# A change to a kernel

A Trainium2 kernel in Tile. Each change is traced through the code before it is run; then its result is given, and at the end why.

## The reference

~~~python
import jax, jax.numpy as jnp
from jax import lax
import numpy as np
D_MODEL = 2048
BATCH = 1
SEQ = 1024
DEPTH = 1
D_MIX = D_MODEL
D_A = D_MIX // 2
CHUNK = 128
A_GROUPS = 8
A_GROUP_W = D_A // A_GROUPS
D_B = D_MIX - D_A
HEAD_DIM = 64
N_Q_HEADS = D_B // HEAD_DIM
N_KV_HEADS = 4
Q_PER_KV = N_Q_HEADS // N_KV_HEADS
D_KV = N_KV_HEADS * HEAD_DIM
WINDOW = 128
BLOCK = WINDOW
ROPE_THETA = 10000.0
NORM_EPS = 1e-5
SPLIT_SIZES = (D_A, D_A, D_A, D_B, D_KV, D_KV, D_B)
D_IN = sum(SPLIT_SIZES)
kernel_name = "hymba_gmlp_swa_sink_adaln"
def rms_norm(x, g):
    xf = x.astype(jnp.float32)
    y = xf * lax.rsqrt(jnp.mean(xf * xf, axis=-1, keepdims=True) + NORM_EPS)
    return (y * g.astype(jnp.float32)).astype(x.dtype)
def layer_norm(x, g, b):
    xf = x.astype(jnp.float32)
    mu = jnp.mean(xf, axis=-1, keepdims=True)
    xc = xf - mu
    var = jnp.mean(xc * xc, axis=-1, keepdims=True)
    y = xc * lax.rsqrt(var + NORM_EPS)
    return (y * g.astype(jnp.float32) + b.astype(jnp.float32)).astype(x.dtype)
def modulate(h, shift, scale):
    return h * (1.0 + scale[:, None, :]) + shift[:, None, :]
def rope_tables(seq, dtype):
    inv_freq = ROPE_THETA ** (-jnp.arange(0, HEAD_DIM, 2, dtype=jnp.float32) / HEAD_DIM)
    ang = jnp.arange(seq, dtype=jnp.float32)[:, None] * inv_freq[None, :]
    return jnp.cos(ang).astype(dtype), jnp.sin(ang).astype(dtype)
def apply_rope(x, cos, sin):
    x1, x2 = jnp.split(x, 2, axis=-1)
    c = cos[None, :, None, :]
    s = sin[None, :, None, :]
    return jnp.concatenate([x1 * c - x2 * s, x2 * c + x1 * s], axis=-1)
def chunked_spatial_gating(u, v, ln_g, ln_b, w_s, b_s):
    bsz, seq, _ = v.shape
    n_chunks = seq // CHUNK
    v = layer_norm(v, ln_g, ln_b)
    vg = v.reshape(bsz, n_chunks, CHUNK, A_GROUPS, A_GROUP_W)
    w = w_s * jnp.tril(jnp.ones((CHUNK, CHUNK), w_s.dtype))[None]
    s = jnp.einsum('gts,bcsgd->bctgd', w, vg) + b_s.T[None, None, :, :, None]
    return u * s.reshape(bsz, seq, D_A)
def sliding_window_sink_attention(q, k, v, sinks):
    bsz, seq = q.shape[0], q.shape[1]
    nb = seq // BLOCK
    qb = q.reshape(bsz, nb, BLOCK, N_KV_HEADS, Q_PER_KV, HEAD_DIM)
    kb = k.reshape(bsz, nb, BLOCK, N_KV_HEADS, HEAD_DIM)
    vb = v.reshape(bsz, nb, BLOCK, N_KV_HEADS, HEAD_DIM)
    pad = ((0, 0), (1, 0), (0, 0), (0, 0), (0, 0))
    k_band = jnp.concatenate([jnp.pad(kb, pad)[:, :-1], kb], axis=2)
    v_band = jnp.concatenate([jnp.pad(vb, pad)[:, :-1], vb], axis=2)
    scale = HEAD_DIM ** -0.5
    scores = jnp.einsum('bnqkgd,bnjkd->bnkgqj', qb, k_band).astype(jnp.float32) * scale
    blk = jnp.arange(nb)[:, None]
    qpos = blk * BLOCK + jnp.arange(BLOCK)[None, :]
    kpos = (blk - 1) * BLOCK + jnp.arange(2 * BLOCK)[None, :]
    rel = qpos[:, :, None] - kpos[:, None, :]
    valid = (rel >= 0) & (rel < WINDOW) & (kpos[:, None, :] >= 0)
    scores = jnp.where(valid[None, :, None, None, :, :], scores, -jnp.inf)
    sink = sinks.astype(jnp.float32).reshape(N_KV_HEADS, Q_PER_KV)[None, None, :, :, None, None]
    m = jnp.maximum(jnp.max(scores, axis=-1, keepdims=True), sink)
    p = jnp.exp(scores - m)
    denom = jnp.sum(p, axis=-1, keepdims=True) + jnp.exp(sink - m)
    probs = (p / denom).astype(v.dtype)
    out = jnp.einsum('bnkgqj,bnjkd->bnqkgd', probs, v_band)
    return out.reshape(bsz, seq, N_Q_HEADS * HEAD_DIM)
def setup_inputs(seed: int = 0) -> dict:
    key = jax.random.key(seed)
    ks = jax.random.split(key, 16)
    f32 = jnp.float32
    ada_std = 0.2 * D_MODEL ** -0.5
    return {
        "x": jax.random.normal(ks[0], (BATCH, SEQ, D_MODEL), f32),
        "c": jax.random.normal(ks[1], (BATCH, D_MODEL), f32),
        "w_ada": jax.random.normal(ks[2], (DEPTH, D_MODEL, 3 * D_MODEL), f32) * ada_std,
        "b_ada": jax.random.normal(ks[3], (DEPTH, 3 * D_MODEL), f32) * 0.02,
        "norm_g": 1.0 + 0.02 * jax.random.normal(ks[4], (DEPTH, D_MODEL), f32),
        "w_in": jax.random.normal(ks[5], (DEPTH, D_MODEL, D_IN), f32) * D_MODEL ** -0.5,
        "ln_v_g": 1.0 + 0.02 * jax.random.normal(ks[6], (DEPTH, D_A), f32),
        "ln_v_b": 0.02 * jax.random.normal(ks[7], (DEPTH, D_A), f32),
        "w_spatial": jax.random.normal(ks[8], (DEPTH, A_GROUPS, CHUNK, CHUNK), f32) * (0.5 * CHUNK ** -0.5),
        "b_spatial": 1.0 + 0.02 * jax.random.normal(ks[9], (DEPTH, A_GROUPS, CHUNK), f32),
        "sinks": 0.5 * jax.random.normal(ks[10], (DEPTH, N_Q_HEADS), f32),
        "w_out": jax.random.normal(ks[11], (DEPTH, D_MIX, D_MODEL), f32) * D_MIX ** -0.5,
        "w_ada_final": jax.random.normal(ks[12], (D_MODEL, 2 * D_MODEL), f32) * ada_std,
        "b_ada_final": jax.random.normal(ks[13], (2 * D_MODEL,), f32) * 0.02,
        "final_norm_g": 1.0 + 0.02 * jax.random.normal(ks[14], (D_MODEL,), f32),
    }
def reference(x, c, w_ada, b_ada, norm_g, w_in, ln_v_g, ln_v_b, w_spatial, b_spatial,
              sinks, w_out, w_ada_final, b_ada_final, final_norm_g):
    bsz, seq, _ = x.shape
    c_act = jax.nn.silu(c)
    cos, sin = rope_tables(seq, x.dtype)
    offs = np.cumsum((0,) + SPLIT_SIZES)[:-1].tolist()[1:]
    for l in range(DEPTH):
        mod = c_act @ w_ada[l] + b_ada[l]
        shift, scale, gate = jnp.split(mod, 3, axis=-1)
        h = modulate(rms_norm(x, norm_g[l]), shift, scale)
        proj = h @ w_in[l]
        u_a, v_a, z_a, q, k, v, z_b = jnp.split(proj, offs, axis=-1)
        y_a = chunked_spatial_gating(u_a, v_a, ln_v_g[l], ln_v_b[l], w_spatial[l], b_spatial[l])
        q = apply_rope(q.reshape(bsz, seq, N_Q_HEADS, HEAD_DIM), cos, sin)
        k = apply_rope(k.reshape(bsz, seq, N_KV_HEADS, HEAD_DIM), cos, sin)
        v = v.reshape(bsz, seq, N_KV_HEADS, HEAD_DIM)
        y_b = sliding_window_sink_attention(q, k, v, sinks[l])
        y = jnp.concatenate([y_a * jax.nn.silu(z_a), y_b * jax.nn.silu(z_b)], axis=-1)
        x = x + gate[:, None, :] * (y @ w_out[l])
    mod_f = c_act @ w_ada_final + b_ada_final
    shift_f, scale_f = jnp.split(mod_f, 2, axis=-1)
    return modulate(rms_norm(x, final_norm_g), shift_f, scale_f)
_first_inputs = setup_inputs
def setup_inputs(seed=0):
    import zlib
    import numpy as np
    out = dict(_first_inputs(seed))
    spreads = {}
    factors = {'b_ada': 5.787,
     'norm_g': 8.0,
     'ln_v_g': 32.299,
     'ln_v_b': 33.233,
     'w_spatial': 2.975,
     'b_spatial': 32.889,
     'sinks': 64.0,
     'final_norm_g': 7.786,
     'b_ada_final': 2.701}
    for name, (base, spread) in spreads.items():
        noise = np.random.default_rng([zlib.crc32(name.encode()), seed]).standard_normal(out[name].shape)
        drawn = base * np.exp(spread * noise) if base else spread * noise
        out[name] = __import__('jax').numpy.asarray(drawn.astype(out[name].dtype))
    for name, factor in factors.items():
        out[name] = (out[name] * factor).astype(out[name].dtype)
    return out
_narrow_inputs = setup_inputs
def setup_inputs(seed=0):
    out = dict(_narrow_inputs(seed))
    wider = {'ln_v_g': 4.56, 'ln_v_b': 4.56, 'b_spatial': 4.57, 'sinks': 12.0, 'final_norm_g': 3.12}
    for name, times in wider.items():
        mean = out[name].mean()
        out[name] = (mean + times * (out[name] - mean)).astype(out[name].dtype)
    return out
_drawn_inputs = setup_inputs
def setup_inputs(seed=0):
    import zlib
    import numpy as np
    out = dict(_drawn_inputs(seed))
    spreads = {}
    factors = {}
    for name, (base, spread) in spreads.items():
        noise = np.random.default_rng([zlib.crc32(name.encode()), seed]).standard_normal(out[name].shape)
        drawn = base * np.exp(spread * noise) if base else spread * noise
        out[name] = __import__('jax').numpy.asarray(drawn.astype(out[name].dtype))
    for name, factor in factors.items():
        out[name] = (out[name] * factor).astype(out[name].dtype)
    return out
~~~

## The kernel

This version passes the check below.

~~~python
from collections import deque
from contextlib import ExitStack, nullcontext
import numpy as np
import concourse.bass as bass
import concourse.tile as tile
from concourse import mybir
from concourse._compat import with_exitstack
F32 = mybir.dt.float32
F32R = mybir.dt.float32r
AF = mybir.ActivationFunctionType
ALU = mybir.AluOpType
P = 128
D = 2048
S = 1024
HALF = 512
KT = D // P
EPS = 1e-5
NEG = -1e30
NF = 14
NR = 40
GROUPS = ["u0", "u1", "kv", "q0", "q1", "va0", "va1", "zb0", "zb1", "za0", "za1"]
GI = {g: i for i, g in enumerate(GROUPS)}
ADA = {"scale": 0, "shift": 1, "gate": 2, "scale_f": 3, "shift_f": 4}
C_G, C_B, C_FG, C_LG, C_LB, NCOL = 0, 16, 96, 112, 120, 128
def R(t):
    return t.bitcast(F32R)
@with_exitstack
def hybrid_layer(ctx: ExitStack, tc: tile.TileContext, A, out):
    nc = tc.nc
    sp, act, dve, pool, pe = nc.sync, nc.scalar, nc.vector, nc.gpsimd, nc.tensor
    sb = ctx.enter_context(tc.tile_pool(name="sb", bufs=1))
    psum = ctx.enter_context(tc.tile_pool(name="psum", bufs=1, space=bass.MemoryType.PSUM))
    dram = ctx.enter_context(tc.tile_pool(name="dram", bufs=1, space=bass.MemoryType.DRAM))
    def st(shape, name):
        return sb.tile(shape, F32, tag=name, name=name)
    smalls, turn = {}, {}
    def sm(w, tag, bufs=4, p=P):
        i = turn.get(tag, 0)
        turn[tag] = i + 1
        key = (tag, i % bufs)
        if key not in smalls:
            smalls[key] = st([p, w], f"{tag}_s{i}")
        return smalls[key]
    banks8 = {t: [psum.tile([P, 512], F32, tag=f"{t}{i}", name=f"{t}{i}") for i in range(4)] for t in ("mm", "att")}
    def four(tag):
        return banks8[tag]
    sc_bank, pt_bank, pv_bank = banks8["att"][:2], banks8["att"][2], banks8["att"][3]
    cols = st([P, NCOL], "cols")
    cb = st([P, D], "cb")
    ident = st([P, P], "ident")
    mask = [st([P, 256], f"mask{i}") for i in range(2)]
    ones = st([P, P], "ones")
    tril = st([P, P], "tril")
    snk = st([P, 16], "snk")
    nsnk = st([P, 16], "nsnk")
    mhalf = st([P, 4], "mhalf")
    scale_c = st([P, KT], "scale_c")
    shift_c = st([P, KT], "shift_c")
    gate_c = st([P, KT], "gate_c")
    scf_c = st([P, KT], "scf_c")
    shf_c = st([P, KT], "shf_c")
    corr = st([P, 16], "corr")
    corr2 = st([P, 8], "corr2")
    rx = [st([P, 4], f"rx{h}") for h in range(2)]
    ssx = st([P, 8], "ssx")
    w_raw = [st([P, 2, 512], f"wr{i}") for i in range(3)]
    w_hi = [st([P, 512], f"wh{i}") for i in range(3)]
    w_lo = [st([P, 512], f"wl{i}") for i in range(3)]
    ring = [st([P, 1024], f"ring{i}") for i in range(3)]
    K1 = [st([P, 640], f"k1_{j}") for j in range(4)]
    K2 = [st([P, 640], f"k2_{j}") for j in range(4)]
    V = [st([P, 4, P], f"v{j}") for j in range(5)]
    Y = [st([P, 2, 512], f"y{j}") for j in range(8)]
    F = [st([P, 512], f"t{i}") for i in range(NF)]
    free = deque(F)
    free_r = deque(st([P, 512], f"r{i}") for i in range(NR))
    cs, pring, tt, zz, misc = F[0:2], F[2:5], F[5:9], F[9:13], F[13]
    def al():
        return free.popleft()
    def fr(*ts):
        free.extend(ts)
    def alr():
        return free_r.popleft()
    def frr(*ts):
        free_r.extend(ts)
    rows_d = dram.tile([5, KT, P], F32, name="rows_d")
    raws = list(w_raw)
    nw = [0, 0]
    lo_pool = [False]
    ahead = [False]
    def boost():
        return tc.high_priority() if ahead[0] else nullcontext()
    def chunk(src):
        r = raws[nw[0] % len(raws)]
        nw[0] += 1
        with boost():
            sp.dma_start(out=r, in_=src)
        return r
    def split_w(r, kk, keep=None):
        i = nw[1] % 3
        nw[1] += 1
        with boost():
            if keep is not None:
                act.activation(R(keep[:, :256]), r[:, kk, 256:], AF.Copy)
                dve.tensor_tensor(R(keep[:, 256:512]), r[:, kk, 256:], keep[:, :256], op=ALU.subtract)
                act.activation(R(w_hi[i][:, :256]), r[:, kk, :256], AF.Copy)
                dve.tensor_tensor(R(w_lo[i][:, :256]), r[:, kk, :256], w_hi[i][:, :256], op=ALU.subtract)
                return R(w_hi[i]), R(w_lo[i])
            act.activation(R(w_hi[i]), r[:, kk, :], AF.Copy)
            (pool if lo_pool[0] else dve).tensor_tensor(R(w_lo[i]), r[:, kk, :], w_hi[i], op=ALU.subtract)
        return R(w_hi[i]), R(w_lo[i])
    nr = [0]
    rings = list(ring)
    def next_ring():
        i = nr[0]
        nr[0] += 1
        return rings[i % len(rings)]
    def mod_col(kind, kt, dst):
        acc = C_B + 16 * ADA[kind] + kt
        prev = cols[:, acc:acc + 1]
        for hf in range(2):
            t = next_ring()
            sp.dma_start(out=t, in_=A["ada"][ADA[kind], kt][:, hf * 1024:hf * 1024 + 1024])
            o = sm(1, "pc") if hf == 0 else dst
            dve.tensor_tensor_reduce(t, t, cb[:, hf * 1024:hf * 1024 + 1024], scale=1.0, scalar=prev,
                                     op0=ALU.mult, op1=ALU.add, accum_out=o)
            prev = o
            yield
    def x_stat(t):
        for hf in range(2):
            r = next_ring()
            sp.dma_start(out=r, in_=A["xn"][4 + t][:, hf * 1024:hf * 1024 + 1024])
            act.activation(r, r, AF.Square, accum_out=ssx[:, 2 * t + hf:2 * t + hf + 1])
            yield
    def rstd_cols(dst, ss, n):
        dve.tensor_scalar(ss, ss, 1.0 / n, EPS, op0=ALU.mult, op1=ALU.add)
        pool.tensor_tensor(dst, ss, mhalf[:, :dst.shape[1]], op=ALU.pow)
    def spread(cols_, b, dst, dg):
        for t in range(4):
            dve.tensor_scalar(dg[:, t * P:t * P + P], ident, cols_[:, t:t + 1], None, op0=ALU.mult)
        for t in range(4):
            pe.matmul(b[:, t * P:t * P + P], lhsT=ones, rhs=dg[:, t * P:t * P + P], start=True, stop=True)
        act.activation(dst, b, AF.Copy)
    def to_row(i, c):
        pe.transpose(pv_bank[:KT, :P], c, ident)
        t = sm(P, "row", bufs=1, p=KT)
        act.activation(t, pv_bank[:KT, :P], AF.Copy)
        sp.dma_start(out=rows_d[i], in_=t)
    def load_row(i, pc, t):
        src = rows_d[i].rearrange("k p -> (k p)")[pc * 512:pc * 512 + 512]
        sp.dma_start(out=t, in_=src.partition_broadcast(P))
        return t
    def mm3(o, lh, ll, rh, rl, first, last):
        pe.matmul(o, lhsT=lh, rhs=rh, start=first, stop=False)
        pe.matmul(o, lhsT=lh, rhs=rl, start=False, stop=False)
        pe.matmul(o, lhsT=ll, rhs=rh, start=False, stop=last)
    Hh, Hl = [None] * KT, [None] * KT
    def feature_major(ps, c, W, kt):
        w = slice(c * P, c * P + P)
        mm3(ps, W[0][:, w], W[1][:, w], R(Hh[kt]), R(Hl[kt]), kt == 0, kt == KT - 1)
    def token_major(ps, t, W, kt, w, opens=True, closes=True):
        tk = slice(t * P, t * P + P)
        mm3(ps, R(Hh[kt])[:, tk], R(Hl[kt])[:, tk], W[0][:, w], W[1][:, w], opens and kt == 0, closes and kt == KT - 1)
    def kt_step(g, banks, W, kt):
        if g == "kv":
            for c in range(2):
                feature_major(banks[c], c, W, kt)
            for t in range(4):
                token_major(banks[2 + t // 2][:, (t % 2) * 256:(t % 2) * 256 + 256], t, W, kt, slice(256, 512),
                            t % 2 == 0, t % 2 == 1)
        elif g in ("va0", "va1"):
            for t in range(4):
                token_major(banks[t], t, W, kt, slice(0, 512))
        else:
            for c in range(4):
                feature_major(banks[c], c, W, kt)
    bg = deque()
    def background(n):
        while n > 0 and bg:
            try:
                next(bg[0])
                n -= 1
            except StopIteration:
                bg.popleft()
    def project(gs, tags, per_kt=None, bgn=None, after_kt=None):
        banks = {g: four(t) for g, t in zip(gs, tags)}
        for pr in range(8):
            Ws = {}
            for kk in range(2):
                kt = 2 * pr + kk
                if per_kt is not None:
                    per_kt(kt)
                for g in gs:
                    if g not in Ws:
                        Ws[g] = chunk(A["win"][GI[g], pr])
                    kt_step(g, banks[g], split_w(Ws[g], kk), kt)
                if after_kt is not None:
                    after_kt(kt)
            if bgn:
                background(bgn[pr % len(bgn)])
        return banks
    def grab(dst, ps):
        with tc.high_priority():
            act.activation(dst, ps, AF.Copy)
    def rope(X1, X2, ta, tb, cos, sin):
        dve.tensor_tensor(ta, X1, cos, op=ALU.mult)
        pool.tensor_tensor(tb, X2, sin, op=ALU.mult)
        dve.tensor_tensor(ta, ta, tb, op=ALU.subtract)
        dve.tensor_tensor(tb, X1, sin, op=ALU.mult)
        pool.tensor_tensor(X2, X2, cos, op=ALU.mult)
        dve.tensor_tensor(X2, X2, tb, op=ALU.add)
        act.activation(R(X1), ta, AF.Copy)
        dve.tensor_tensor(R(ta), ta, X1, op=ALU.subtract)
        act.activation(R(tb), X2, AF.Copy)
        dve.tensor_tensor(R(X2), X2, tb, op=ALU.subtract)
        return X1, tb, ta, X2
    def k_stack(parts, j):
        h1, h2, l1, l2 = parts
        rs = slice(32 * j, 32 * j + 32)
        for k, (a, b) in ((K1[j], (h1, h2)), (K2[j], (l1, l2))):
            for r, s in enumerate((a, b, a, b)):
                sp.dma_start(out=k[32 * r:32 * r + 32, P:], in_=s[rs])
    def q_stack(parts, pair):
        Q = [alr() for _ in range(2)]
        for i in range(2):
            hh = 2 * pair + i
            for r, s in enumerate(parts):
                sp.dma_start(out=Q[i][32 * r:32 * r + 32], in_=s[32 * hh:32 * hh + 32])
        return Q
    def v_stage(ps):
        for t in range(4):
            src = ps[t // 2][:, (t % 2) * 256:(t % 2) * 256 + 256].rearrange("p (k d) -> p k d", k=4)
            v = V[1 + t]
            act.activation(R(v[:, :, 0:64]), src, AF.Copy)
            dve.tensor_tensor(R(v[:, :, 64:128]), src, v[:, :, 0:64], op=ALU.subtract)
    def attend(h, kv, pair, n, Q):
        h0 = 4 * kv + 2 * pair
        sps = sc_bank[turn.get("sc", 0) % 2]
        turn["sc"] = turn.get("sc", 0) + 1
        mk = mask[1 if (h == 0 and n == 0) else 0]
        p = pring[turn["sc"] % len(pring)]
        nm, d2, e2, r2 = sm(2, "nm"), sm(2, "d2"), sm(2, "e2"), sm(2, "r2")
        for i in range(2):
            o = sps[:, 256 * i:256 * i + 256]
            q = R(Q[i])[:, n * P:n * P + P]
            pe.matmul(o, lhsT=q, rhs=R(K1[kv])[:, n * P:n * P + 256], start=True, stop=False)
            pe.matmul(o, lhsT=q, rhs=R(K2[kv])[:, n * P:n * P + 256], start=False, stop=True)
            dve.tensor_tensor_reduce(p[:, 256 * i:256 * i + 256], o, mk, scale=-0.125, scalar=nsnk[:, h0 + i:h0 + i + 1],
                                     op0=ALU.add, op1=ALU.min, accum_out=nm[:, i:i + 1])
        dve.tensor_tensor(e2, snk[:, h0:h0 + 2], nm, op=ALU.add)
        for i in range(2):
            pi = p[:, 256 * i:256 * i + 256]
            act.activation(pi, pi, AF.Exp, bias=nm[:, i:i + 1], scale=-1.0, accum_out=d2[:, i:i + 1])
        act.activation(e2, e2, AF.Exp)
        dve.tensor_tensor(d2, d2, e2, op=ALU.add)
        dve.reciprocal(r2, d2)
        for i in range(2):
            pi = p[:, 256 * i:256 * i + 256]
            act.activation(pi, pi, AF.Copy, scale=r2[:, i:i + 1])
        pt, pv = pt_bank, pv_bank
        for j in range(2):
            for i in range(2):
                c = 256 * j + P * i
                pe.transpose(pt[:, c:c + P], p[:, 256 * i + P * j:256 * i + P * j + P], ident)
        ph, pl = alr(), alr()
        act.activation(R(ph), pt, AF.Copy)
        dve.tensor_tensor(R(pl), pt, ph, op=ALU.subtract)
        for j in range(2):
            v = R(V[n + j])[:, kv, :]
            pe.matmul(pv[:, :256], lhsT=v, rhs=R(ph)[:, 256 * j:256 * j + 256], start=j == 0, stop=False)
            pe.matmul(pv[:, :256], lhsT=v, rhs=R(pl)[:, 256 * j:256 * j + 256], start=False, stop=j == 1)
        frr(ph, pl)
        y = Y[4 + kv][:, pair, n * P:n * P + P]
        tmp = sm(P, "av", bufs=2)
        act.activation(tmp[:64], pv[64:, :P], AF.Copy)
        act.activation(tmp[64:], pv[:64, P:256], AF.Copy)
        dve.tensor_tensor(y[:64], pv[:64, :P], tmp[:64], op=ALU.add)
        dve.tensor_tensor(y[64:], pv[64:, P:256], tmp[64:], op=ALU.add)
    def pair_units(h, kv, pair, Q):
        for n in range(4):
            attend(h, kv, pair, n, Q)
        frr(*Q)
    def x_pair(kv):
        return Y[4 + kv][:, 0, :], Y[4 + kv][:, 1, :]
    def tpair(i):
        return tt[2 * (i % 2)], tt[2 * (i % 2) + 1]
    def attention(h, ps, kvs, kparts=None):
        a, b = kvs
        parts = rope(*x_pair(a), *tpair(a + 1), *cs)
        if kparts is not None:
            k_stack(kparts, 0)
        Q0, Q1 = q_stack(parts, 0), q_stack(parts, 1)
        if kparts is not None:
            for j in range(1, 4):
                k_stack(kparts, j)
        pair_units(h, a, 0, Q0)
        parts = rope(*x_pair(b), *tpair(b + 1), *cs)
        Q0 = q_stack(parts, 0)
        pair_units(h, a, 1, Q1)
        Q1 = q_stack(parts, 1)
        pair_units(h, b, 0, Q0)
        pair_units(h, b, 1, Q1)
    def prep_spatial():
        wsp, rg = next_ring(), next_ring()
        sp.dma_start(out=wsp.rearrange("p (g t) -> p g t", g=8), in_=A["wsT"])
        sp.dma_start(out=rg, in_=A["bs"].rearrange("g t -> (g t)").partition_broadcast(P))
        dve.tensor_tensor(wsp.rearrange("p (g t) -> p g t", g=8), wsp.rearrange("p (g t) -> p g t", g=8),
                          tril.unsqueeze(1).broadcast_to((P, 8, P)), op=ALU.mult)
        for q in range(2):
            b = sc_bank[q]
            for i in range(4):
                pe.matmul(b[:, i * P:i * P + P], lhsT=ones, rhs=wsp[:, (4 * q + i) * P:(4 * q + i + 1) * P], start=True, stop=True)
            for i in range(4):
                g = 4 * q + i
                ri = rg[:, g * P:g * P + P]
                dve.scalar_tensor_tensor(ri, b[:, i * P:i * P + P], cols[:, C_LB + g:C_LB + g + 1], ri, op0=ALU.mult, op1=ALU.add)
        return wsp, rg
    def gating(h):
        wsp, rg = prep_spatial()
        if h == 0:
            cr = [tt[3], misc]
            for i in range(2):
                load_row(4, i, cr[i])
        for t in range(4):
            va = [Y[t][:, i, :] for i in range(2)]
            if h == 0:
                for i in range(2):
                    dve.scalar_tensor_tensor(va[i], va[i], rx[0][:, t:t + 1], cr[i], op0=ALU.mult, op1=ALU.add)
            stt, mv, rs = sm(12, "bst"), sm(2, "mv"), sm(1, "rs")
            for i in range(2):
                dve.bn_stats(stt[:, 6 * i:6 * i + 6], va[i])
            dve.bn_aggr(mv, stt.rearrange("p (a b) -> p a b", a=2))
            dve.tensor_scalar(mv[:, 1:2], mv[:, 1:2], EPS, None, op0=ALU.add)
            pool.tensor_tensor(rs, mv[:, 1:2], mhalf[:, :1], op=ALU.pow)
            for i in range(2):
                dve.tensor_scalar(va[i], va[i], mv[:, 0:1], rs, op0=ALU.subtract, op1=ALU.mult)
        S_ = cs + pring[:3] + tt[:3]
        for g in range(8):
            b = banks8["att"][g % 4]
            for t in range(4):
                pe.matmul(b[:, t * P:t * P + P], lhsT=Y[t][:, g // 4, (g % 4) * P:(g % 4) * P + P],
                          rhs=wsp[:, g * P:g * P + P], start=True, stop=True)
            dve.scalar_tensor_tensor(S_[g].rearrange("p (a b) -> p a b", a=4), b.rearrange("p (a b) -> p a b", a=4),
                                     cols[:, C_LG + g:C_LG + g + 1],
                                     rg[:, g * P:g * P + P].unsqueeze(1).broadcast_to((P, 4, P)),
                                     op0=ALU.mult, op1=ALU.add)
        return S_
    def silu_gate(ps, base):
        for c in range(4):
            with tc.high_priority():
                act.activation(zz[c], ps[c], AF.Silu)
        for c in range(4):
            y = Y[base + c // 2][:, c % 2, :]
            dve.tensor_tensor(y, y, zz[c], op=ALU.mult)
    def u_gate(ps, base, s):
        for c in range(4):
            grab(Y[base + c // 2][:, c % 2, :], ps[c])
        for c in range(4):
            y = Y[base + c // 2][:, c % 2, :]
            dve.tensor_tensor(y, y, s[c], op=ALU.mult)
    def build_h(kt, x, rb):
        sh = shift_c[:, kt:kt + 1]
        dve.scalar_tensor_tensor(x, x, scale_c[:, kt:kt + 1], rb, op0=ALU.mult, op1=ALU.mult)
        act.activation(R(Hh[kt]), x, AF.Identity, bias=sh)
        dve.scalar_tensor_tensor(R(Hl[kt]), x, sh, Hh[kt], op0=ALU.add, op1=ALU.subtract)
    ORDER = [4, 5, 6, 7, 0, 1, 2, 3]
    def split_y(js):
        for j in js:
            for i in range(2):
                a, b = alr(), alr()
                act.activation(R(a), Y[j][:, i, :], AF.Copy)
                dve.tensor_tensor(R(b), Y[j][:, i, :], a, op=ALU.subtract)
                Hh[2 * j + i], Hl[2 * j + i] = a, b
    def out_evac(ps, t, c0, w, grow, ssq, k, am):
        s = al()
        x = Y[2 * t + c0 // 1024][:, (c0 // 512) % 2, c0 % 512:c0 % 512 + w]
        dve.tensor_tensor(s[:, :w], ps, grow, op=ALU.mult)
        dve.tensor_tensor(x, x, s[:, :w], op=ALU.add)
        act.activation(s[:, :w], x, AF.Square, accum_out=ssq[:, k:k + 1])
        if am is not None:
            dve.tensor_tensor(x, x, am, op=ALU.mult)
        fr(s)
    def y_mm(ps, f, t, Wh, Wl, first, last):
        tk = slice(t * P, t * P + P)
        mm3(ps, R(Hh[f])[:, tk], R(Hl[f])[:, tk], Wh, Wl, first, last)
    def out_phase(h, bgn):
        G = [load_row(0, c, al()) for c in range(4)]
        Am = [load_row(1, c, al()) for c in range(4)] if h else [None] * 4
        Bm = [load_row(2, c, al()) for c in range(4)] if h else [None] * 4
        for j in ORDER:
            t, hf = 4 * h + j // 2, j % 2
            sp.dma_start(out=Y[j], in_=A["xn"][t][:, hf * 1024:hf * 1024 + 1024])
        ssq = sm(20, "ssq", bufs=2)
        for c in range(4):
            if c == 3 and h:
                break
            bk = four("att" if c % 2 == 0 else "mm")
            for pr in range(8):
                raw = chunk(A["wout"][c, pr])
                for kk in range(2):
                    W = split_w(raw, kk)
                    f = 2 * ORDER[pr] + kk
                    for t in range(4):
                        y_mm(bk[t], f, t, W[0], W[1], pr == 0 and kk == 0, pr == 7 and kk == 1)
                    if c == 3:
                        frr(Hh[f], Hl[f])
                background(bgn[pr % len(bgn)])
            for t in range(4):
                out_evac(bk[t], t, 512 * c, 512, G[c], ssq, 5 * t + c, Am[c])
        if h == 0:
            fr(*G)
            for t in range(4):
                dve.memset(ssq[:, 5 * t + 4:5 * t + 5], 0.0)
            return ssq
        hold = [alr() for _ in range(8)] + [k[:, :512] for k in K1 + K2]
        bk = four("mm")
        for pr in range(8):
            raw = chunk(A["wout"][3, pr])
            for kk in range(2):
                W = split_w(raw, kk, hold[2 * pr + kk])
                f = 2 * ORDER[pr] + kk
                for t in range(4):
                    y_mm(bk[t][:, :256], f, t, W[0][:, :256], W[1][:, :256], pr == 0 and kk == 0, pr == 7 and kk == 1)
        for t in range(4):
            out_evac(bk[t][:, :256], t, 1536, 256, G[3][:, :256], ssq, 5 * t + 3, Am[3][:, :256])
        bk = four("att")
        for t in range(4):
            for i in range(KT):
                W = R(hold[i])
                y_mm(bk[t][:, :256], 2 * ORDER[i // 2] + i % 2, t, W[:, :256], W[:, 256:512], i == 0, i == KT - 1)
            out_evac(bk[t][:, :256], t, 1792, 256, G[3][:, 256:], ssq, 5 * t + 4, Am[3][:, 256:])
            finish(h, t, ssq, Bm)
    def finish(h, t, ssq, Bm):
        v, r = sm(1, "fv"), sm(1, "frs")
        dve.reduce_sum(v, ssq[:, 5 * t:5 * t + 5], axis=mybir.AxisListType.X)
        rstd_cols(r, v, D)
        for hf in range(2):
            for i in range(2):
                x = Y[2 * t + hf][:, i, :]
                dve.scalar_tensor_tensor(x, x, r, Bm[2 * hf + i], op0=ALU.mult, op1=ALU.add)
            sp.dma_start(out=out[4 * h + t][:, hf * 1024:hf * 1024 + 1024], in_=Y[2 * t + hf].rearrange("p a b -> p (a b)"))
    for q in range(2):
        w = slice(1024 * q, 1024 * q + 1024)
        sp.dma_start(out=cb[:, w], in_=A["c"][w].partition_broadcast(P))
        act.activation(cb[:, w], cb[:, w], AF.Silu)
    pool.memset(ones, 1.0)
    dve.memset(mhalf, -0.5)
    sp.dma_start(out=cols, in_=A["cols"])
    dve.tensor_scalar(cols[:, C_B:C_B + 16], cols[:, C_B:C_B + 16], 1.0, None, op0=ALU.add)
    dve.tensor_scalar(cols[:, C_B + 48:C_B + 64], cols[:, C_B + 48:C_B + 64], 1.0, None, op0=ALU.add)
    X = [F[i // 2] if i % 2 == 0 else Y[4 + i // 4][:, (i // 2) % 2, :] for i in range(KT)]
    acc, rb, sq = F[8], F[9], F[10:12]
    rings = ring + [y.rearrange("p a b -> p (a b)") for y in Y[1:4]]
    raws = w_raw + Y[:1]
    def g1_kt(kt):
        if kt == 2:
            sp.dma_start(out=ident, in_=A["ident"])
        for _ in mod_col("scale", kt, scale_c[:, kt:kt + 1]):
            pass
        sp.dma_start(out=X[kt], in_=A["xT"][0, kt])
        Hh[kt], Hl[kt] = alr(), alr()
        a = scale_c[:, kt:kt + 1]
        dve.tensor_tensor(a, a, cols[:, C_G + kt:C_G + kt + 1], op=ALU.mult)
        act.activation(R(Hh[kt]), X[kt], AF.Copy, scale=a)
        dve.scalar_tensor_tensor(R(Hl[kt]), X[kt], a, Hh[kt], op0=ALU.mult, op1=ALU.subtract)
        if kt == 0:
            act.activation(acc, X[kt], AF.Square)
        else:
            q = sq[kt % 2]
            act.activation(q, X[kt], AF.Square)
            pool.tensor_tensor(acc, acc, q, op=ALU.add)
    vb = project(["va0", "va1"], ["mm", "att"], per_kt=g1_kt)
    rings = list(ring)
    raws = list(w_raw)
    nr[0] = nw[0] = 0
    def g1_evac(i, t):
        grab(Y[t][:, i, :], vb[("va0", "va1")[i]][t])
    g1_evac(0, 0)
    with tc.high_priority():
        b = banks8["mm"][0]
        for t in range(4):
            pe.matmul(b[:, t:t + 1], lhsT=acc[:, t * P:t * P + P], rhs=ones[:, :1], start=True, stop=True)
        v4 = sm(4, "v4")
        dve.tensor_scalar(v4, b[:, :4], 1.0 / D, EPS, op0=ALU.mult, op1=ALU.add)
        pool.tensor_tensor(rx[0], v4, mhalf, op=ALU.pow)
        spread(rx[0], b, rb, sq[0])
    for i in range(2):
        for t in range(4):
            if i + t:
                g1_evac(i, t)
    def g2_kt(kt):
        for _ in mod_col("shift", kt, shift_c[:, kt:kt + 1]):
            pass
        build_h(kt, X[kt], rb)
    kq = project(["kv", "q0"], ["att", "mm"], per_kt=g2_kt)
    sp.dma_start(out=tril, in_=A["tril"])
    for i in range(2):
        sp.dma_start(out=mask[i], in_=A["mask"][i])
    sp.dma_start(out=snk, in_=A["sinks"].partition_broadcast(P))
    dve.tensor_scalar(nsnk, snk, -1.0, None, op0=ALU.mult)
    for j in range(4):
        pool.memset(K1[j][:, :P], 0.0)
        pool.memset(K2[j][:, :P], 0.0)
    pool.memset(V[0], 0.0)
    def gate_bg():
        for kt in range(KT):
            yield from mod_col("gate", kt, gate_c[:, kt:kt + 1])
        to_row(0, gate_c)
        for t in range(4):
            yield from x_stat(t)
    def corr_bg():
        to_row(3, shift_c)
        for pc in range(4):
            load_row(3, pc, misc)
            for c2 in range(4):
                t = next_ring()
                sp.dma_start(out=t, in_=A["wvaT"][pc, c2])
                for i in range(2):
                    c = 2 * c2 + i
                    acc_ = corr[:, c:c + 1] if pc % 2 else corr2[:, c:c + 1]
                    prev = 0.0 if pc == 0 else (corr2 if pc % 2 else corr)[:, c:c + 1]
                    ti = t[:, 512 * i:512 * i + 512]
                    dve.tensor_tensor_reduce(ti, ti, misc, scale=1.0, scalar=prev,
                                             op0=ALU.mult, op1=ALU.add, accum_out=acc_)
                yield
        to_row(4, corr)
    def final_bg():
        for kt in range(KT):
            yield from mod_col("scale_f", kt, scf_c[:, kt:kt + 1])
        dve.tensor_tensor(scf_c, scf_c, cols[:, C_FG:C_FG + 16], op=ALU.mult)
        for kt in range(KT):
            yield from mod_col("shift_f", kt, shf_c[:, kt:kt + 1])
    dve.memset(corr, 0.0)
    bg.append(corr_bg())
    bg.append(gate_bg())
    def half(h, kq):
        ahead[0] = True
        for i, n in enumerate(("cos", "sin")):
            sp.dma_start(out=cs[i], in_=A[n][h])
        kx = tpair(0)
        for i in range(2):
            grab(kx[i], kq["kv"][i])
        v_stage(kq["kv"][2:])
        def q_grab(ps, kvs):
            for i in range(4):
                grab(x_pair(kvs[i // 2])[i % 2], ps[i])
        q_grab(kq["q0"], (0, 1))
        kparts = rope(*kx, zz[0] if h else pring[0], zz[1] if h else pring[1], *cs)
        attention(h, kq["q0"], (0, 1), kparts)
        lo_pool[0] = True
        q1 = project(["q1"], ["mm"], bgn=(1,))["q1"]
        q_grab(q1, (2, 3))
        attention(h, q1, (2, 3))
        if h:
            for i, g in enumerate(("va0", "va1")):
                ps = project([g], ["mm"])[g]
                for t in range(4):
                    grab(Y[t][:, i, :], ps[t])
        silu_gate(project(["zb0"], ["mm"], bgn=(1,))["zb0"], 4)
        silu_gate(project(["zb1"], ["mm"], bgn=(1,))["zb1"], 6)
        s = gating(h)
        lo_pool[0] = False
        u_gate(project(["u0"], ["mm"], bgn=(1,))["u0"], 0, s[:4])
        u_gate(project(["u1"], ["mm"], bgn=(1,))["u1"], 2, s[4:])
        silu_gate(project(["za0"], ["mm"], bgn=(1,))["za0"], 0)
        def release(kt):
            frr(Hh[kt], Hl[kt])
        ps = project(["za1"], ["mm"], bgn=(1,), after_kt=release)["za1"]
        split_y((4, 5, 6, 7))
        split_y((0, 1))
        silu_gate(ps, 2)
        split_y((2, 3))
        if h == 0:
            background(1000)
            bg.append(final_bg())
        ssq = out_phase(h, (2,))
        if h == 0:
            background(1000)
            to_row(1, scf_c)
            to_row(2, shf_c)
        return ssq
    ssq = half(0, kq)
    for t in [cb[:, 512 * i:512 * i + 512] for i in range(4)]:
        fr(t)
    v4 = sm(4, "v4")
    sx = ssx.rearrange("p (t two) -> p t two", two=2)
    dve.tensor_tensor(v4, sx[:, :, 0], sx[:, :, 1], op=ALU.add)
    rstd_cols(rx[1], v4, D)
    rb, dg = al(), al()
    with tc.high_priority():
        spread(rx[1], pt_bank, rb, dg)
    fr(dg)
    for kt in range(KT):
        x = al()
        sp.dma_start(out=x, in_=A["xT"][1, kt])
        Hh[kt], Hl[kt] = alr(), alr()
        build_h(kt, x, rb)
        fr(x)
    fr(rb)
    Am = [load_row(1, c, al()) for c in range(4)]
    Bm = [load_row(2, c, al()) for c in range(4)]
    for t in range(4):
        for c in range(4):
            x = Y[2 * t + c // 2][:, c % 2, :]
            dve.tensor_tensor(x, x, Am[c], op=ALU.mult)
        finish(0, t, ssq, Bm)
    fr(*Am, *Bm)
    for j in range(4):
        act.activation(R(K1[j][:, :P]), K1[j][:, 512:], AF.Copy)
        act.activation(R(K2[j][:, :P]), K2[j][:, 512:], AF.Copy)
    V[0], V[4] = V[4], V[0]
    kq = project(["kv"], ["att"])
    kq.update(project(["q0"], ["mm"]))
    half(1, kq)
def kernel(x, c, w_ada, b_ada, norm_g, w_in, ln_v_g, ln_v_b, w_spatial, b_spatial,
           sinks, w_out, w_ada_final, b_ada_final, final_norm_g):
    import concourse.bacc as bacc
    from concourse.bass_utils import run_bass_kernel_spmd
    def col(v):
        return np.asarray(v).reshape(-1, P).T
    x = np.asarray(x).reshape(S, D)
    w_ada = np.asarray(w_ada)[0]
    w_fin = np.asarray(w_ada_final)
    b_ada = np.asarray(b_ada)[0]
    b_fin = np.asarray(b_ada_final)
    w_in = np.asarray(w_in)[0]
    w_out = np.asarray(w_out)[0]
    parts = [w_ada[:, D:2 * D], w_ada[:, :D], w_ada[:, 2 * D:], w_fin[:, D:], w_fin[:, :D]]
    biases = [b_ada[D:2 * D], b_ada[:D], b_ada[2 * D:], b_fin[D:], b_fin[:D]]
    ada = np.stack([p.T.reshape(KT, P, D) for p in parts])
    cols = np.concatenate([col(np.asarray(norm_g)[0])] + [col(b) for b in biases]
                          + [col(final_norm_g), col(np.asarray(ln_v_g)[0]), col(np.asarray(ln_v_b)[0])], axis=1)
    u, va, za = w_in[:, :1024], w_in[:, 1024:2048], w_in[:, 2048:3072]
    q, k, v, zb = w_in[:, 3072:4096], w_in[:, 4096:4352], w_in[:, 4352:4608], w_in[:, 4608:]
    qp = q.reshape(D, 4, 4, 2, 32).transpose(0, 1, 3, 2, 4).reshape(D, 1024)
    kp = k.reshape(D, 4, 2, 32).transpose(0, 2, 1, 3).reshape(D, 256)
    blocks = {"u0": u[:, :512], "u1": u[:, 512:], "kv": np.concatenate([kp, v], 1), "q0": qp[:, :512], "q1": qp[:, 512:],
              "va0": va[:, :512], "va1": va[:, 512:], "zb0": zb[:, :512], "zb1": zb[:, 512:],
              "za0": za[:, :512], "za1": za[:, 512:]}
    win = np.stack([blocks[g].reshape(8, 2, P, 512).transpose(0, 2, 1, 3) for g in GROUPS])
    wout = w_out.reshape(8, 2, P, 4, 512).transpose(3, 0, 2, 1, 4)[:, [4, 5, 6, 7, 0, 1, 2, 3]]
    inv = (np.float32(10000.0) ** (-np.arange(0, 64, 2, dtype=np.float32) / np.float32(64))).astype(np.float32)
    ang = (np.arange(S, dtype=np.float32)[:, None] * inv[None, :]).astype(np.float32)
    cos = np.tile(np.cos(ang).T, (4, 1)).reshape(P, 2, 512).transpose(1, 0, 2)
    sin = np.tile(np.sin(ang).T, (4, 1)).reshape(P, 2, 512).transpose(1, 0, 2)
    qi, kj = np.arange(P)[:, None], np.arange(256)[None, :]
    rel = qi + P - kj
    ok = (rel >= 0) & (rel < P)
    mask = np.stack([np.where(ok, 0.0, NEG), np.where(ok & (kj >= P), 0.0, NEG)]).astype(np.float32)
    arrays = {
        "xT": x.T.reshape(KT, P, 2, 512).transpose(2, 0, 1, 3),
        "xn": x.reshape(8, P, D),
        "c": np.asarray(c).reshape(D),
        "ada": ada,
        "cols": cols,
        "wvaT": va.T.reshape(4, 2, P, 4, 512).transpose(3, 0, 2, 1, 4).reshape(4, 4, P, 1024),
        "win": win,
        "wout": wout,
        "wsT": np.asarray(w_spatial)[0].transpose(2, 0, 1),
        "bs": np.asarray(b_spatial)[0],
        "sinks": np.asarray(sinks)[0],
        "cos": cos, "sin": sin, "mask": mask,
        "ident": np.eye(P, dtype=np.float32),
        "tril": np.triu(np.ones((P, P), np.float32)),
    }
    arrays = {n: np.ascontiguousarray(a) for n, a in arrays.items()}
    nc = bacc.Bacc("TRN2", target_bir_lowering=False, num_devices=1, dynamic_dma_scratch_size=1024)
    A = {n: nc.dram_tensor(n, a.shape, mybir.dt.from_np(a.dtype), kind="ExternalInput").ap() for n, a in arrays.items()}
    out = nc.dram_tensor("out", (8, P, D), F32, kind="ExternalOutput").ap()
    with tile.TileContext(nc) as tc:
        hybrid_layer(tc, A, out)
    r = run_bass_kernel_spmd(nc, [arrays], core_ids=[0])
    return r.results[0]["out"].reshape(1, S, D)
~~~

## The check

Each version is built for the chip and then run in the instruction-level simulator with its race detector on. The run must end, and the outputs must be finite and agree with the reference within bounds. A version can fail by a data race, a semaphore race, a deadlock, NaN or inf, wrong values, a read of memory that it has not written, or a refusal by the build. The simulator fills memory that was never written with NaN and refuses most reads of bytes that still belong to an earlier tile. Tile gives a tile its slot at its first write; tiles of one tag take their slots in the order in which the code first writes them, while other ready work may be reordered; a deadlock over slots is found when the kernel is built.

## Change 1, to the kernel above

~~~diff
--- before.py
+++ after.py
@@ -175,6 +175,21 @@
             for c in range(4):
                 feature_major(banks[c], c, W, kt)
     bg = deque()
+    side = []
+    credit = [0.0, 0.0]
+    def tick():
+        credit[0] += credit[1]
+        while credit[0] >= 1 and side:
+            credit[0] -= 1
+            try:
+                next(side[0])
+                settle()
+            except StopIteration:
+                side.pop(0)
+    def drain():
+        while side:
+            credit[0] = 1
+            tick()
     def background(n):
         while n > 0 and bg:
             try:
@@ -196,6 +211,7 @@
                     kt_step(g, banks[g], split_w(Ws[g], kk), kt)
                 if after_kt is not None:
                     after_kt(kt)
+                tick()
             if bgn:
                 background(bgn[pr % len(bgn)])
         return banks
@@ -233,38 +249,43 @@
             v = V[1 + t]
             act.activation(R(v[:, :, 0:64]), src, AF.Copy)
             dve.tensor_tensor(R(v[:, :, 64:128]), src, v[:, :, 0:64], op=ALU.subtract)
-    def attend(h, kv, pair, n, Q):
+    def scores(h, kv, pair, n, Q):
+        i0 = turn.get("sc", 0)
+        turn["sc"] = i0 + 1
         h0 = 4 * kv + 2 * pair
-        sps = sc_bank[turn.get("sc", 0) % 2]
-        turn["sc"] = turn.get("sc", 0) + 1
+        sps, p = sc_bank[i0 % 2], pring[i0 % len(pring)]
         mk = mask[1 if (h == 0 and n == 0) else 0]
-        p = pring[turn["sc"] % len(pring)]
         nm, d2, e2, r2 = sm(2, "nm"), sm(2, "d2"), sm(2, "e2"), sm(2, "r2")
+        ps = [p[:, 256 * i:256 * i + 256] for i in range(2)]
         for i in range(2):
             o = sps[:, 256 * i:256 * i + 256]
             q = R(Q[i])[:, n * P:n * P + P]
             pe.matmul(o, lhsT=q, rhs=R(K1[kv])[:, n * P:n * P + 256], start=True, stop=False)
             pe.matmul(o, lhsT=q, rhs=R(K2[kv])[:, n * P:n * P + 256], start=False, stop=True)
-            dve.tensor_tensor_reduce(p[:, 256 * i:256 * i + 256], o, mk, scale=-0.125, scalar=nsnk[:, h0 + i:h0 + i + 1],
+        for i in range(2):
+            o = sps[:, 256 * i:256 * i + 256]
+            dve.tensor_tensor_reduce(ps[i], o, mk, scale=-0.125, scalar=nsnk[:, h0 + i:h0 + i + 1],
                                      op0=ALU.add, op1=ALU.min, accum_out=nm[:, i:i + 1])
         dve.tensor_tensor(e2, snk[:, h0:h0 + 2], nm, op=ALU.add)
         for i in range(2):
-            pi = p[:, 256 * i:256 * i + 256]
-            act.activation(pi, pi, AF.Exp, bias=nm[:, i:i + 1], scale=-1.0, accum_out=d2[:, i:i + 1])
+            act.activation(ps[i], ps[i], AF.Exp, bias=nm[:, i:i + 1], scale=-1.0, accum_out=d2[:, i:i + 1])
         act.activation(e2, e2, AF.Exp)
         dve.tensor_tensor(d2, d2, e2, op=ALU.add)
         dve.reciprocal(r2, d2)
-        for i in range(2):
-            pi = p[:, 256 * i:256 * i + 256]
-            act.activation(pi, pi, AF.Copy, scale=r2[:, i:i + 1])
-        pt, pv = pt_bank, pv_bank
+        act.activation(ps[0], ps[0], AF.Copy, scale=r2[:, 0:1])
+        dve.tensor_tensor(ps[1], ps[1], r2[:, 1:2].broadcast_to((P, 256)), op=ALU.mult)
+        return p
+    def probs_t(p):
         for j in range(2):
             for i in range(2):
                 c = 256 * j + P * i
-                pe.transpose(pt[:, c:c + P], p[:, 256 * i + P * j:256 * i + P * j + P], ident)
+                pe.transpose(pt_bank[:, c:c + P], p[:, 256 * i + P * j:256 * i + P * j + P], ident)
         ph, pl = alr(), alr()
-        act.activation(R(ph), pt, AF.Copy)
-        dve.tensor_tensor(R(pl), pt, ph, op=ALU.subtract)
+        act.activation(R(ph), pt_bank, AF.Copy)
+        dve.tensor_tensor(R(pl), pt_bank, ph, op=ALU.subtract)
+        return ph, pl
+    def values(kv, pair, n, ph, pl):
+        pv = pv_bank
         for j in range(2):
             v = R(V[n + j])[:, kv, :]
             pe.matmul(pv[:, :256], lhsT=v, rhs=R(ph)[:, 256 * j:256 * j + 256], start=j == 0, stop=False)
@@ -276,30 +297,35 @@
         act.activation(tmp[64:], pv[:64, P:256], AF.Copy)
         dve.tensor_tensor(y[:64], pv[:64, :P], tmp[:64], op=ALU.add)
         dve.tensor_tensor(y[64:], pv[64:, P:256], tmp[64:], op=ALU.add)
-    def pair_units(h, kv, pair, Q):
-        for n in range(4):
-            attend(h, kv, pair, n, Q)
-        frr(*Q)
     def x_pair(kv):
         return Y[4 + kv][:, 0, :], Y[4 + kv][:, 1, :]
     def tpair(i):
         return tt[2 * (i % 2)], tt[2 * (i % 2) + 1]
-    def attention(h, ps, kvs, kparts=None):
-        a, b = kvs
-        parts = rope(*x_pair(a), *tpair(a + 1), *cs)
-        if kparts is not None:
-            k_stack(kparts, 0)
-        Q0, Q1 = q_stack(parts, 0), q_stack(parts, 1)
-        if kparts is not None:
-            for j in range(1, 4):
-                k_stack(kparts, j)
-        pair_units(h, a, 0, Q0)
-        parts = rope(*x_pair(b), *tpair(b + 1), *cs)
-        Q0 = q_stack(parts, 0)
-        pair_units(h, a, 1, Q1)
-        Q1 = q_stack(parts, 1)
-        pair_units(h, b, 0, Q0)
-        pair_units(h, b, 1, Q1)
+    Qs, parts = {}, {}
+    def rope_q(kv):
+        parts[kv] = rope(*x_pair(kv), *tpair(kv), *cs)
+    def stack(kv, pair):
+        Qs[kv, pair] = q_stack(parts[kv], pair)
+    done = [0]
+    def attention(h):
+        units = [(kv, pair, n) for kv in range(4) for pair in range(2) for n in range(4)]
+        p, pt = {}, {}
+        for s_ in range(len(units) + 3):
+            if 0 <= s_ - 2 < len(units):
+                pt[s_ - 2] = probs_t(p.pop(s_ - 2))
+            if 0 <= s_ - 3:
+                values(*units[s_ - 3], *pt.pop(s_ - 3))
+                done[0] = s_ - 2
+            if s_ < len(units):
+                kv, pair, n = units[s_]
+                p[s_] = scores(h, kv, pair, n, Qs[kv, pair])
+                if n == 3:
+                    frr(*Qs.pop((kv, pair)))
+                    if kv < 3:
+                        stack(kv + 1, pair)
+                if pair == 0 and n == 2 and kv < 3:
+                    rope_q(kv + 1)
+            yield
     def prep_spatial():
         wsp, rg = next_ring(), next_ring()
         sp.dma_start(out=wsp.rearrange("p (g t) -> p g t", g=8), in_=A["wsT"])
@@ -315,17 +341,15 @@
                 ri = rg[:, g * P:g * P + P]
                 dve.scalar_tensor_tensor(ri, b[:, i * P:i * P + P], cols[:, C_LB + g:C_LB + g + 1], ri, op0=ALU.mult, op1=ALU.add)
         return wsp, rg
-    def gating(h):
-        wsp, rg = prep_spatial()
+    def norm_v(h):
         if h == 0:
-            cr = [tt[3], misc]
             for i in range(2):
-                load_row(4, i, cr[i])
+                load_row(4, i, zz[i])
         for t in range(4):
             va = [Y[t][:, i, :] for i in range(2)]
             if h == 0:
                 for i in range(2):
-                    dve.scalar_tensor_tensor(va[i], va[i], rx[0][:, t:t + 1], cr[i], op0=ALU.mult, op1=ALU.add)
+                    dve.scalar_tensor_tensor(va[i], va[i], rx[0][:, t:t + 1], zz[i], op0=ALU.mult, op1=ALU.add)
             stt, mv, rs = sm(12, "bst"), sm(2, "mv"), sm(1, "rs")
             for i in range(2):
                 dve.bn_stats(stt[:, 6 * i:6 * i + 6], va[i])
@@ -334,7 +358,9 @@
             pool.tensor_tensor(rs, mv[:, 1:2], mhalf[:, :1], op=ALU.pow)
             for i in range(2):
                 dve.tensor_scalar(va[i], va[i], mv[:, 0:1], rs, op0=ALU.subtract, op1=ALU.mult)
-        S_ = cs + pring[:3] + tt[:3]
+            yield
+    S_ = cs + pring + tt[:3]
+    def spatial(wsp, rg):
         for g in range(8):
             b = banks8["att"][g % 4]
             for t in range(4):
@@ -344,14 +370,22 @@
                                      cols[:, C_LG + g:C_LG + g + 1],
                                      rg[:, g * P:g * P + P].unsqueeze(1).broadcast_to((P, 4, P)),
                                      op0=ALU.mult, op1=ALU.add)
-        return S_
-    def silu_gate(ps, base):
+            if g % 2:
+                yield
+    waiting = []
+    def z_mul(base):
+        for c in range(4):
+            y = Y[base + c // 2][:, c % 2, :]
+            dve.tensor_tensor(y, y, zz[c], op=ALU.mult)
+    def settle():
+        while waiting and done[0] >= waiting[0][1]:
+            z_mul(waiting.pop(0)[0])
+    def silu_gate(ps, base, need=0):
         for c in range(4):
             with tc.high_priority():
                 act.activation(zz[c], ps[c], AF.Silu)
-        for c in range(4):
-            y = Y[base + c // 2][:, c % 2, :]
-            dve.tensor_tensor(y, y, zz[c], op=ALU.mult)
+        waiting.append((base, need))
+        settle()
     def u_gate(ps, base, s):
         for c in range(4):
             grab(Y[base + c // 2][:, c % 2, :], ps[c])
@@ -535,33 +569,51 @@
     bg.append(gate_bg())
     def half(h, kq):
         ahead[0] = True
+        done[0], credit[0], credit[1] = 0, 0.0, 0.0
         for i, n in enumerate(("cos", "sin")):
             sp.dma_start(out=cs[i], in_=A[n][h])
-        kx = tpair(0)
         for i in range(2):
-            grab(kx[i], kq["kv"][i])
-        v_stage(kq["kv"][2:])
+            grab(zz[2 + i], kq["kv"][i])
         def q_grab(ps, kvs):
             for i in range(4):
                 grab(x_pair(kvs[i // 2])[i % 2], ps[i])
         q_grab(kq["q0"], (0, 1))
-        kparts = rope(*kx, zz[0] if h else pring[0], zz[1] if h else pring[1], *cs)
-        attention(h, kq["q0"], (0, 1), kparts)
-        lo_pool[0] = True
-        q1 = project(["q1"], ["mm"], bgn=(1,))["q1"]
+        kparts = rope(zz[2], zz[3], zz[0], zz[1], *cs)
+        k_stack(kparts, 0)
+        rope_q(0)
+        stack(0, 0)
+        v_stage(kq["kv"][2:])
+        stack(0, 1)
+        for j in range(1, 4):
+            k_stack(kparts, j)
+        lo_pool[0] = h == 0
+        side.append(attention(h))
+        def start(kt):
+            if kt == 7:
+                credit[0], credit[1] = 0.0, (0.75 if h == 0 else 0.58)
+        q1 = project(["q1"], ["mm"], bgn=(1,), after_kt=start)["q1"]
         q_grab(q1, (2, 3))
-        attention(h, q1, (2, 3))
         if h:
             for i, g in enumerate(("va0", "va1")):
                 ps = project([g], ["mm"])[g]
                 for t in range(4):
                     grab(Y[t][:, i, :], ps[t])
-        silu_gate(project(["zb0"], ["mm"], bgn=(1,))["zb0"], 4)
-        silu_gate(project(["zb1"], ["mm"], bgn=(1,))["zb1"], 6)
-        s = gating(h)
+        silu_gate(project(["zb0"], ["mm"], bgn=(1,))["zb0"], 4, 16)
+        ln = norm_v(h)
+        def ln_step(kt):
+            if kt >= 6 and kt % 2 == 0:
+                next(ln, None)
+        zb1 = project(["zb1"], ["mm"], bgn=(1,), after_kt=ln_step)["zb1"]
+        for _ in ln:
+            pass
+        silu_gate(zb1, 6, 32)
+        wr = prep_spatial()
+        side.append(spatial(*wr))
+        ps = project(["u0"], ["mm"], bgn=(1,))["u0"]
+        drain()
         lo_pool[0] = False
-        u_gate(project(["u0"], ["mm"], bgn=(1,))["u0"], 0, s[:4])
-        u_gate(project(["u1"], ["mm"], bgn=(1,))["u1"], 2, s[4:])
+        u_gate(ps, 0, S_[:4])
+        u_gate(project(["u1"], ["mm"], bgn=(1,))["u1"], 2, S_[4:])
         silu_gate(project(["za0"], ["mm"], bgn=(1,))["za0"], 0)
         def release(kt):
             frr(Hh[kt], Hl[kt])
~~~

### Trace

1. The hunks in diff order, without judgement.
 - `side`, `credit`, `tick()` and `drain()` form a second generator queue. `project` calls `tick()` after each kt.
 - `attend` becomes `scores` (`sc_bank`, `pring`), `probs_t` (`pt_bank`, two tiles from `free_r`) and `values` (`pv_bank`, `Y[4+kv]`). One scaling moves to `dve` with a broadcast `r2`.
 - `attention` becomes a generator over 32 units, with `Qs`, `parts`, `rope_q`, `stack` and `done`.
 - `gating` becomes `norm_v` (correction rows in `zz[0..1]`), `prep_spatial` (two rings, `sc_bank`) and the generator `spatial` (all `att` banks, `S_`).
 - `silu_gate` defers its multiply through `waiting` and `settle`.
 - `half` is reordered. K parts use `zz`, and `spatial` runs inside the `u0` projection.

2. `free_r` capacity. There are `NR = 40` tiles and Hh/Hl hold 32, so 8 remain. Two live Q stacks take 4. At step s, `probs_t` allocates its pair before `values` frees the older one, which gives at most 4. The total is exactly 8. At n == 3, `frr(*Qs.pop(...))` precedes `stack(kv + 1, pair)`, so no `popleft` meets an empty deque.

3. Attention pipeline buffers. In half 0 step 0 writes `pring[0]`, step 1 `pring[1]` and step 2 `pring[2]`, with `probs_t` of unit 0 first in step 2. Step 3 rewrites `pring[0]` only after that transpose in program order. A middle trip, s = 17, transposes unit 15, finishes unit 14 and scores unit 17. The last trip is s = 34, which runs `values` of unit 31 and sets `done[0] = 32`. The small tiles of `scores` rotate over 4, enough for operands consumed inside one step.

4. Does `values` destroy rope parts still needed? `rope` leaves X1 and X2 in `Y[4+kv]`. `stack(kv, 0)` and `stack(kv, 1)` are both issued during the units of kv-1, or before the generator for kv 0. The first `values` write to `Y[4+kv]` follows both. `tpair(kv+1)` is the opposite pair, and its last user kv-1 is already stacked.

5. Are q heads 2 and 3 grabbed before `rope_q(2)`? That call sits at unit (1,0,2), s = 10. In half 0, `start` sets the rate to 0.75 at kt 7. The nine ticks of `q1` give 6.75 credits, hence 6 steps (s = 0..5). At 0.58 in half 1 they give 5.22, hence 5 steps. `q_grab(q1, (2, 3))` follows and precedes s = 10.

6. Does `zz` survive the deferred multiply of `zb0`? After `zb0` half 0 has had 25 ticks, 18.75 credits, 18 steps, so `done` is 15 and need 16 is unmet. The first `zb1` tick makes 19.5, step s = 18 sets `done` to 16, and `settle()` multiplies at kt 0. `norm_v` first writes `zz` at kt 6. Half 1 reaches 57 * 0.58 = 33 steps before `zb0` is evacuated, so it settles immediately. This suspicion closes on the arithmetic.

7. Is DRAM row 4 written before `load_row(4, i, zz[i])`? `corr_bg` yields 16 times, consumed by 8 background calls in `q1` and 8 in `zb0`. The next call, after kt 1 of `zb1`, resumes past the loop and runs `to_row(4, corr)`. The load comes at kt 6, after it.

8. Banks. `to_row` writes and evacuates `pv_bank` between `tick()` calls, and `values` also finishes with it inside one step. `prep_spatial` uses `sc_bank` between attention steps, while every `scores` call reads its own bank before yielding. The `mm` projection uses other banks. `pool` gets only SBUF operands, and the new `dve` scaling has SBUF inputs of matching start partition.

9. Lifetime of `wsp` and `rg`. `wsp, rg = next_ring(), next_ring()` takes two of the buffers in `rings`, reset to `list(ring)`, three tiles. The old `gating` consumed both before any further `next_ring`. Now `side.append(spatial(*wr))` leaves them live during `project(["u0"], ["mm"], bgn=(1,))`. Does anything else rotate the rings there?

10. Background contents in half 0: 24 calls have passed by the end of `zb1`, 16 for `corr_bg` and 8 for `gate_bg`. `gate_bg` has 32 gate steps plus 8 statistic steps, so it is far from empty. Each gate step does `t = next_ring()`, a DMA into `t`, and a `tensor_tensor_reduce` that writes its product back into `t`.

11. Name the prep rings a and b, the third c. In `u0`, the call after kt 1 takes c. The call after kt 3 takes a, which is `wsp`. The call after kt 5 takes b, which is `rg`. The one after kt 7 takes c again.

12. When does `spatial` first run? After `zb1` there were 41 ticks, 30.75 credits, 30 steps. Attention needs 35 steps plus one credit for `StopIteration`, 36 in all. Credit 37 arrives at tick 50 (37.5), which is kt 8 of `u0`. The first spatial pair is therefore emitted after both a and b have been overwritten. Later pairs come at about kt 10, 11 and 12, when further background calls have hit the rings again.

13. Does an ordering rule rescue this? `wsp` and `rg` are the same persistent tiles as the rings, allocated once in `ring`. Dependencies follow emission order: the gate DMA is emitted before the spatial matmul, so the matmul waits for it and reads ada products. That is neither a race nor a stale-tile read, and the bytes are written and finite.

14. Size of the error. `spatial` multiplies normalised v by ada times silu(c) products instead of the masked `w_spatial`, and adds similar tiny numbers instead of `rg`, whose true bias term is around 33. The gated `y_a` for all 512 tokens of half 0 loses its main term. It passes through `w_out`, so those output rows are far off. Half 1 has an empty `bg` after `background(1000)`, so its rings stay intact.

15. Remaining places. K parts in `zz[0..3]` are stacked before any `silu_gate`. The second multiply with need 32 settles at s = 34, during `u0`, before `za0` writes `zz`. `S_` reuses `cs`, `pring` and `tt` only after attention ends. `drain()` leaves no generator behind.

16. Weighing: no deadlock, space fault or race was found. The overwrite of `wsp` and `rg` by background `next_ring` calls is fixed by emission order and is certain on every schedule. The forecast is finite output with wrong values in the first half of the sequence.

Verdict before the run: it gives wrong values (chance of passing: 3 in 100).

### Result

The version gave wrong values.

~~~text
output 0 (1, 1024, 2048): relative error 9.920e-01 (under 2e-2 is asked for); farthest at (0, 421, 461): 53.63308334350586 for -79.16399383544922
~~~

## Trying a fix

Steps 9 to 12 found this fault. The message's row 421 lies in half 0, where background `next_ring` calls overwrite `wsp` and `rg`; 53.63308334350586 for -79.16399383544922 and relative error 9.920e-01 fit the lost gating term.

~~~diff
--- before.py
+++ after.py
@@ -610,5 +610,5 @@
         wr = prep_spatial()
         side.append(spatial(*wr))
-        ps = project(["u0"], ["mm"], bgn=(1,))["u0"]
+        ps = project(["u0"], ["mm"])["u0"]
         drain()
         lo_pool[0] = False
~~~

With no background call in `u0`, nothing calls `next_ring` between `prep_spatial` and `drain()`, so both tiles reach every `spatial` step intact. Eight gate steps move later: the remaining 24 fit `u1`, `za0` and `za1`, and `background(1000)` finishes the row and statistics before `out_phase`. Ticks, credits and tile counts stay unchanged. The remaining risk is a second fault in the attention pipeline that the large error concealed; the recount finds none. Chance of passing: 92 in 100.

The patched version passed the check.

The run confirms that the values come right once background calls stop during `u0`; the patched version was not run on a chip. The patch cures the fault, because `wsp` and `rg` keep their bytes until `drain()`. It gives up the interleaving of eight gate steps of half 0 with that projection. Restricting the rotation to the third ring tile during `u0` would be another place to mend it.

## Why change 1 failed

The deciding rule comes from the code: `ring` holds tiles allocated once and `next_ring()` reuses them by index without regard to live readers. Dependencies keep emission order, so a reader emitted after a later write gets the later bytes. Before the change, no `background` call stood between the fill and the last read inside `gating`. A chip would be harmed too, because the ordered program itself computes this; not run on a chip.

The trace in hindsight. The forecast was right. Steps 9 to 13 decided it. Step 12 is false in "Later pairs come at about kt 10, 11 and 12". Credits 38, 39 and 40 arrive at ticks 51 (38.25), 52 (39.0) and 54 (40.5), which are kt 9, 10 and 12; the conclusion stands. Step 15 says that the multiply with need 32 settles during `u0`; that holds for half 0 alone. In half 1 step s = 34 comes at tick 61 (35.38), in `zb1`, so `silu_gate(zb1, 6, 32)` settles at once, still before `za0` writes `zz`. The first result settles that the run ends with finite values, and its farthest point fits the loss in half 0. It does not show half 1 separately. The patched version passes with the rest of the change in place, so no second fault that the check can see was hidden.

To carry over. When a consumer is moved into a generator that interleaves with other work, count every rotation of the buffers it still holds between the fill and the last read, including calls made by background generators.
